# SSD scan output: y computed channel-major straight into PSUM, with the y copy, the PE transposes and their semaphores removed

A Trainium2 kernel in raw Bass, reviewed for correctness before it was run.

## The reference

~~~python
import math
import jax, jax.numpy as jnp
from jax import lax
import numpy as np
D_MODEL = 1024
BATCH = 1
SEQ = 256
DEPTH = 2
ATT_HEADS = 8
ATT_HEAD_DIM = 64
ATT_V_DIM = 2 * ATT_HEAD_DIM
ROPE_DIM = ATT_HEAD_DIM // 4
ROPE_THETA = 500000.0
Q_BLOCK = 128
SSM_INNER = 2 * D_MODEL
SSM_HEAD_DIM = 64
SSM_HEADS = SSM_INNER // SSM_HEAD_DIM
SSM_GROUPS = 8
SSM_STATE = 128
SSM_CONV = 5
SSM_CHUNK = 128
DT_MIN = 0.001
DT_MAX = 0.1
PEER_HEADS = 8
PEER_KEYS = 128
PEER_EXPERTS = PEER_KEYS * PEER_KEYS
PEER_KEY_DIM = 256
PEER_HALF = PEER_KEY_DIM // 2
PEER_TOPK = 16
PEER_BLOCK = 128
RMS_EPS = 1e-6
Q_COLS = ATT_HEADS * 2 * ATT_HEAD_DIM
K_COLS = ATT_HEADS * 2 * ATT_HEAD_DIM
V_COLS = ATT_HEADS * ATT_V_DIM
Z_COLS = SSM_INNER
XBC_COLS = SSM_INNER + 2 * SSM_GROUPS * SSM_STATE
DT_COLS = 2 * SSM_HEADS
GATE_COLS = 2 * D_MODEL
IN_COLS = Q_COLS + K_COLS + V_COLS + Z_COLS + XBC_COLS + DT_COLS + GATE_COLS
SPLIT_POINTS = (Q_COLS,
                Q_COLS + K_COLS,
                Q_COLS + K_COLS + V_COLS,
                Q_COLS + K_COLS + V_COLS + Z_COLS,
                Q_COLS + K_COLS + V_COLS + Z_COLS + XBC_COLS,
                Q_COLS + K_COLS + V_COLS + Z_COLS + XBC_COLS + DT_COLS)
kernel_name = "hybrid_diffattn_ssd_peer_encoder"
def rmsnorm(x, g):
    xf = x.astype(jnp.float32)
    y = xf * lax.rsqrt(jnp.mean(xf * xf, axis=-1, keepdims=True) + RMS_EPS)
    return y.astype(x.dtype) * g
def rotary_tables(positions, dtype):
    inv_freq = ROPE_THETA ** (-jnp.arange(0, ROPE_DIM, 2, dtype=jnp.float32) / ROPE_DIM)
    ang = positions.astype(jnp.float32)[..., None] * inv_freq
    cos = jnp.cos(ang)[:, :, None, None, :].astype(dtype)
    sin = jnp.sin(ang)[:, :, None, None, :].astype(dtype)
    return cos, sin
def partial_rotary(t, cos, sin):
    half = ROPE_DIM // 2
    r1, r2, rest = t[..., :half], t[..., half:ROPE_DIM], t[..., ROPE_DIM:]
    return jnp.concatenate([r1 * cos - r2 * sin, r2 * cos + r1 * sin, rest], axis=-1)
def diff_attention(q, k, v, lam):
    b, s, h, _, d = q.shape
    scale = d ** -0.5
    nq = s // Q_BLOCK
    qb = q.reshape(b, nq, Q_BLOCK, h, 2, d).transpose(1, 0, 2, 3, 4, 5)
    def block(qblk):
        sc = jnp.einsum('bqhcd,bkhcd->bhcqk', qblk, k).astype(jnp.float32) * scale
        p = jax.nn.softmax(sc, axis=-1)
        w = p[:, :, 0] - lam * p[:, :, 1]
        return jnp.einsum('bhqk,bkhe->bqhe', w.astype(v.dtype), v)
    out = lax.map(block, qb)
    return out.transpose(1, 0, 2, 3, 4).reshape(b, s, h, 2 * d)
def centred_dwconv(u, w, bias):
    width, ch = w.shape
    out = lax.conv_general_dilated(
        u, w[:, None, :].astype(u.dtype), window_strides=(1,),
        padding=[(width // 2, width // 2)],
        dimension_numbers=('NWC', 'WIO', 'NWC'), feature_group_count=ch)
    return out + bias
def segsum(a):
    t = a.shape[-1]
    cs = jnp.cumsum(a, axis=-1)
    diff = cs[..., :, None] - cs[..., None, :]
    mask = jnp.tril(jnp.ones((t, t), dtype=bool))
    return jnp.where(mask, diff, -jnp.inf)
def ssd_scan(x, dt, a_neg, bm, cm):
    b, l, h, p = x.shape
    g, n = bm.shape[-2:]
    r = h // g
    c = l // SSM_CHUNK
    q = SSM_CHUNK
    xs = (x.astype(jnp.float32) * dt[..., None]).reshape(b, c, q, g, r, p)
    a = (dt * a_neg).reshape(b, c, q, g, r).transpose(0, 3, 4, 1, 2)
    bc = bm.reshape(b, c, q, g, n)
    cc = cm.reshape(b, c, q, g, n)
    a_cs = jnp.cumsum(a, axis=-1)
    decay_in = jnp.exp(segsum(a))
    cb = jnp.einsum('bclgn,bcsgn->bgcls', cc, bc)
    y_diag = jnp.einsum('bgrcls,bcsgrp->bclgrp', cb[:, :, None] * decay_in, xs)
    decay_states = jnp.exp(a_cs[..., -1:] - a_cs).transpose(0, 3, 4, 1, 2)
    states = jnp.einsum('bclgn,bclgrp->bcgrpn', bc, xs * decay_states[..., None])
    chunk_a = jnp.pad(a_cs[..., -1], ((0, 0), (0, 0), (0, 0), (1, 0)))
    decay_chunk = jnp.exp(segsum(chunk_a))
    states0 = jnp.concatenate([jnp.zeros_like(states[:, :1]), states], axis=1)
    entry = jnp.einsum('bgrzc,bcgrpn->bzgrpn', decay_chunk, states0)[:, :-1]
    decay_out = jnp.exp(a_cs).transpose(0, 3, 4, 1, 2)
    y_off = jnp.einsum('bclgn,bcgrpn->bclgrp', cc, entry) * decay_out[..., None]
    return (y_diag + y_off).reshape(b, l, h, p).astype(x.dtype)
def mamba2_bidir(z, xbc, dt_raw, conv_w, conv_b, dt_bias, a_log, d_skip, norm_g):
    b, s, _ = z.shape
    xbc = jax.nn.silu(centred_dwconv(xbc, conv_w, conv_b))
    xs, bm, cm = jnp.split(xbc, [SSM_INNER, SSM_INNER + SSM_GROUPS * SSM_STATE], axis=-1)
    xs = xs.reshape(b, s, SSM_HEADS, SSM_HEAD_DIM)
    bm = bm.reshape(b, s, SSM_GROUPS, SSM_STATE)
    cm = cm.reshape(b, s, SSM_GROUPS, SSM_STATE)
    dt = jax.nn.softplus(dt_raw.astype(jnp.float32).reshape(b, s, 2, SSM_HEADS)
                         + dt_bias.astype(jnp.float32))
    a_neg = -jnp.exp(a_log.astype(jnp.float32))
    y_fwd = ssd_scan(xs, dt[:, :, 0], a_neg[0], bm, cm)
    y_bwd = ssd_scan(xs[:, ::-1], dt[:, ::-1, 1], a_neg[1], bm[:, ::-1], cm[:, ::-1])[:, ::-1]
    y = (y_fwd + y_bwd + d_skip[:, None] * xs).reshape(b, s, SSM_INNER)
    return rmsnorm(y * jax.nn.silu(z), norm_g)
def peer_ffn(h, wq, keys, u_tab, v_tab):
    b, s, d = h.shape
    qry = (h @ wq).reshape(b, s, PEER_HEADS, 2, PEER_HALF)
    sc = jnp.einsum('bshcd,hckd->bshck', qry, keys).astype(jnp.float32)
    v1, i1 = lax.top_k(sc[..., 0, :], PEER_TOPK)
    v2, i2 = lax.top_k(sc[..., 1, :], PEER_TOPK)
    cand = (v1[..., :, None] + v2[..., None, :]).reshape(b, s, PEER_HEADS, PEER_TOPK * PEER_TOPK)
    cand_idx = (i1[..., :, None] * PEER_KEYS + i2[..., None, :]).reshape(b, s, PEER_HEADS, PEER_TOPK * PEER_TOPK)
    best, pos = lax.top_k(cand, PEER_TOPK)
    idx = jnp.take_along_axis(cand_idx, pos, axis=-1)
    gate = jax.nn.softmax(best, axis=-1)
    nb = s // PEER_BLOCK
    hk = PEER_HEADS * PEER_TOPK
    hb = h.reshape(b, nb, PEER_BLOCK, d).transpose(1, 0, 2, 3)
    ib = idx.reshape(b, nb, PEER_BLOCK, hk).transpose(1, 0, 2, 3)
    gb = gate.reshape(b, nb, PEER_BLOCK, hk).transpose(1, 0, 2, 3)
    def expert_block(args):
        hx, ix, gx = args
        u = jnp.take(u_tab, ix, axis=0)
        act = jax.nn.gelu(jnp.einsum('btkd,btd->btk', u, hx).astype(jnp.float32), approximate=False)
        wgt = (act * gx).astype(hx.dtype)
        return jnp.einsum('btk,btkd->btd', wgt, jnp.take(v_tab, ix, axis=0))
    out = lax.map(expert_block, (hb, ib, gb))
    return out.transpose(1, 0, 2, 3).reshape(b, s, d)
def setup_inputs(seed: int = 0) -> dict:
    key = jax.random.key(seed)
    ks = jax.random.split(key, 24)
    f32 = jnp.float32
    def nrm(k, shape, scale):
        return jax.random.normal(k, shape, f32) * scale
    def gain(k, shape):
        return 1.0 + 0.02 * jax.random.normal(k, shape, f32)
    x = nrm(ks[0], (BATCH, SEQ, D_MODEL), 1.0)
    offsets = jax.random.randint(ks[1], (BATCH, 1), 0, 4096, dtype=jnp.int32)
    positions = offsets + jnp.arange(SEQ, dtype=jnp.int32)[None, :]
    norm1_g = gain(ks[2], (DEPTH, D_MODEL))
    w_in = nrm(ks[3], (DEPTH, D_MODEL, IN_COLS), D_MODEL ** -0.5)
    gate_b = nrm(ks[4], (DEPTH, GATE_COLS), 0.01)
    diff_lam = nrm(ks[5], (DEPTH, 4, ATT_HEAD_DIM), 0.1)
    subln_g = gain(ks[6], (DEPTH, ATT_V_DIM))
    w_att_br = nrm(ks[7], (DEPTH, V_COLS, D_MODEL), V_COLS ** -0.5)
    conv_w = nrm(ks[8], (DEPTH, SSM_CONV, XBC_COLS), SSM_CONV ** -0.5)
    conv_b = nrm(ks[9], (DEPTH, XBC_COLS), 0.01)
    u = jax.random.uniform(ks[10], (DEPTH, 2, SSM_HEADS), f32)
    dt0 = jnp.exp(u * (math.log(DT_MAX) - math.log(DT_MIN)) + math.log(DT_MIN))
    dt_bias = dt0 + jnp.log(-jnp.expm1(-dt0))
    a_log = jnp.log(jax.random.uniform(ks[11], (DEPTH, 2, SSM_HEADS), f32, 1.0, 16.0))
    d_skip = gain(ks[12], (DEPTH, SSM_HEADS))
    ssm_norm_g = gain(ks[13], (DEPTH, SSM_INNER))
    w_ssm_br = nrm(ks[14], (DEPTH, SSM_INNER, D_MODEL), SSM_INNER ** -0.5)
    w_out = nrm(ks[15], (DEPTH, D_MODEL, D_MODEL), D_MODEL ** -0.5)
    norm2_g = gain(ks[16], (DEPTH, D_MODEL))
    peer_wq = nrm(ks[17], (DEPTH, D_MODEL, PEER_HEADS * PEER_KEY_DIM), D_MODEL ** -0.5)
    peer_keys = nrm(ks[18], (DEPTH, PEER_HEADS, 2, PEER_KEYS, PEER_HALF), PEER_HALF ** -0.5)
    peer_u = nrm(ks[19], (DEPTH, PEER_EXPERTS, D_MODEL), D_MODEL ** -0.5)
    peer_v = nrm(ks[20], (DEPTH, PEER_EXPERTS, D_MODEL), PEER_TOPK ** -0.5)
    final_g = gain(ks[21], (D_MODEL,))
    return {"x": x, "positions": positions, "norm1_g": norm1_g, "w_in": w_in,
            "gate_b": gate_b, "diff_lam": diff_lam, "subln_g": subln_g,
            "w_att_br": w_att_br, "conv_w": conv_w, "conv_b": conv_b,
            "dt_bias": dt_bias, "a_log": a_log, "d_skip": d_skip,
            "ssm_norm_g": ssm_norm_g, "w_ssm_br": w_ssm_br, "w_out": w_out,
            "norm2_g": norm2_g, "peer_wq": peer_wq, "peer_keys": peer_keys,
            "peer_u": peer_u, "peer_v": peer_v, "final_g": final_g}
def reference(x, positions, norm1_g, w_in, gate_b, diff_lam, subln_g, w_att_br,
              conv_w, conv_b, dt_bias, a_log, d_skip, ssm_norm_g, w_ssm_br, w_out,
              norm2_g, peer_wq, peer_keys, peer_u, peer_v, final_g):
    b, s, _ = x.shape
    cos, sin = rotary_tables(positions, x.dtype)
    for l in range(DEPTH):
        lam_init = 0.8 - 0.6 * math.exp(-0.3 * l)
        h = rmsnorm(x, norm1_g[l])
        proj = h @ w_in[l]
        q, k, v, z, xbc, dt_raw, gate_logits = jnp.split(proj, SPLIT_POINTS, axis=-1)
        q = partial_rotary(q.reshape(b, s, ATT_HEADS, 2, ATT_HEAD_DIM), cos, sin)
        k = partial_rotary(k.reshape(b, s, ATT_HEADS, 2, ATT_HEAD_DIM), cos, sin)
        v = v.reshape(b, s, ATT_HEADS, ATT_V_DIM)
        lp = diff_lam[l].astype(jnp.float32)
        lam = jnp.exp(jnp.sum(lp[0] * lp[1])) - jnp.exp(jnp.sum(lp[2] * lp[3])) + lam_init
        att = rmsnorm(diff_attention(q, k, v, lam), subln_g[l]) * (1.0 - lam_init)
        a_out = att.reshape(b, s, V_COLS) @ w_att_br[l]
        m = mamba2_bidir(z, xbc, dt_raw, conv_w[l], conv_b[l], dt_bias[l], a_log[l],
                         d_skip[l], ssm_norm_g[l])
        m_out = m @ w_ssm_br[l]
        g_att, g_ssm = jnp.split(jax.nn.sigmoid(gate_logits + gate_b[l]), 2, axis=-1)
        x = x + (g_att * a_out + g_ssm * m_out) @ w_out[l]
        x = x + peer_ffn(rmsnorm(x, norm2_g[l]), peer_wq[l], peer_keys[l], peer_u[l], peer_v[l])
    return rmsnorm(x, final_g)
_drawn_inputs = setup_inputs
def setup_inputs(seed=0):
    import zlib
    import numpy as np
    out = dict(_drawn_inputs(seed))
    spreads = {}
    factors = {'gate_b': 6.085,
     'subln_g': 7.981,
     'conv_b': 3.12,
     'd_skip': 14.338,
     'ssm_norm_g': 7.365,
     'final_g': 7.59,
     'norm2_g': 4.767}
    for name, (base, spread) in spreads.items():
        noise = np.random.default_rng([zlib.crc32(name.encode()), seed]).standard_normal(out[name].shape)
        drawn = base * np.exp(spread * noise) if base else spread * noise
        out[name] = __import__('jax').numpy.asarray(drawn.astype(out[name].dtype))
    for name, factor in factors.items():
        out[name] = (out[name] * factor).astype(out[name].dtype)
    return out
~~~

## The kernel before

This version passed the check below.

Parts that the change does not touch are left out, as marked.

~~~python
import math
from contextlib import ExitStack
import numpy as np
import concourse.bass as bass
from concourse import mybir
F32 = mybir.dt.float32
U32 = mybir.dt.uint32
I32 = mybir.dt.int32
ALU = mybir.AluOpType
ACT = mybir.ActivationFunctionType
AX = mybir.AxisListType
DEPTH, SEQ, DM = 2, 256, 1024
P = 128
TB = SEQ // P
KD = DM // P
HEADS, HD, VD = 8, 64, 128
ROPE = HD // 4
THETA = 500000.0
INNER, SH, SP_, GROUPS, STATE, CONV = 2048, 32, 64, 8, 128, 5
HPG = SH // GROUPS
XT = INNER // P
NXBC = (INNER + 2 * GROUPS * STATE) // P
PH, PK, TOPK = 8, 128, 16
EXPERTS = PK * PK
SLOTS = PH * TOPK
EPS = 1e-6
NEG = -3.0e38
C_QK, C_V, C_XBC, C_GATT, C_ATT, C_Z, C_GSSM, C_SSM, C_OUT, C_WQ, CHUNKS = 0, 4, 6, 14, 16, 18, 22, 24, 28, 30, 34
M_QK, M_V, M_XBC, M_GATT, M_ATT, M_Z, M_GSSM, M_NORM2, M_ROUTE, FILLS = 4, 12, 16, 32, 36, 40, 48, 52, 56, 72
ROUTE_FILLS = [("q", 0), ("q", 1), ("q", 2), ("s", 0, 0), ("s", 0, 1), ("q", 3), ("q", 4), ("s", 1, 0), ("s", 1, 1),
               ("q", 5), ("q", 6), ("s", 2, 0), ("s", 2, 1), ("q", 7), ("s", 3, 0), ("s", 3, 1)]
PARAM_SIZES = [("n1g", KD), ("n2g", KD), ("sng", XT), ("cw", NXBC * CONV), ("cb", NXBC), ("gb", 2 * KD),
               ("sub", 1), ("dsk", XT), ("dtb", 2 * SH), ("alog", 2 * SH), ("lam", 4 * HD), ("laminit", 1), ("row0", 1)]
PARAM = {}
FILL = {f: M_ROUTE + i for i, f in enumerate(ROUTE_FILLS)}
PARTS = PH // 2
# ... lines 37 to 40 left out
NPAR = _at
CONST_SIZES = [("ident", P), ("tri_le", P), ("tri_ge", P), ("ones", P), ("prot", P), ("iota", TOPK), ("freq", 1)]
CONST = {}
# ... lines 44 to 47 left out
NCONST = _at
PAIR = 2
RING_PAIRS = 6
RING = PAIR * RING_PAIRS
BLOCK_PAIRS = SLOTS // PAIR
PART_PAIRS = BLOCK_PAIRS // (PH // 2)
LAYER_PAIRS = TB * BLOCK_PAIRS
LOG_TERMS = [1.0 / (2 * k + 1) for k in range(8, 0, -1)]
# ... lines 56 to 72 left out
def encoder_kernel(nc, x, positions, consts, params, w_stream, w_dt, keys_t, norm2_rows, final_row,
                   peer_uv, out):
    with ExitStack() as ctx:
# ... lines 76 to 105 left out
        ossq = fixed("ossq", [P, TB * HEADS])
        def const(name):
            return cst[:, CONST[name][0]:CONST[name][1]]
        def param(name, i=0, n=None):
            a = PARAM[name][0] + i
            return par[:, a:(PARAM[name][1] if n is None else a + n)]
        ident, tri_le, tri_ge, ones = const("ident"), const("tri_le"), const("tri_ge"), const("ones")
        arena = base[0]
        at = arena
        xbc, at = place(at, "xbc", [P, NXBC, SEQ])
        qk, at = place(at, "qk", [P, 2 * HEADS, SEQ])
        x_fwd, _ = place(at - 2 * HEADS * SEQ * 4, "x_fwd", [P, TB, INNER])
        attT, _ = place(at, "attT", [P, KD, SEQ])
        x_bwd, _ = place(at, "x_bwd", [P, TB, INNER])
        v_tok, at = place(at + KD * SEQ * 4, "v_tok", [P, TB, DM])
        zT, at = place(at, "zT", [P, XT, SEQ])
        gateT, at = place(at, "gateT", [P, 2 * KD, SEQ])
        temps = at
        m_mat, at = place(at, "m_mat", [P, 2, 6, HPG, P])
        cbm, at = place(at, "cbm", [P, 2, 6, P])
        a_tri, at = place(at, "a_tri", [P, 4, HPG, P])
        y_grp, at = place(at, "y_grp", [P, 2, TB, HPG * SP_])
        dt_v, at = place(at, "dt_v", [P, TB, 2 * SH])
        a_v, at = place(at, "a_v", [P, TB, 2 * SH])
        f_col, at = place(at, "f_col", [P, TB, 2 * SH])
        off_b, at = place(at, "off_b", [P, 2 * SH])
        sp, at2 = place(temps + 16384, "sp", [P, 6, TB * 2 * SH])
        c_tmp, at2 = place(at2, "c_tmp", [P, 2, 2, SEQ])
        xn, _ = place(temps, "xn", [P, TB, DM])
        rot_tmp, at2 = place(at2, "rot_tmp", [P, 2, SEQ])
        e_buf, a3 = place(temps, "e_buf", [P, 2, 2, TB, SEQ])
        wT, a3 = place(a3, "wT", [P, 2, TB, SEQ])
        o_sq, a3 = place(temps, "o_sq", [P, TB * HEADS, VD])
        s_tmp, a3 = place(temps, "s_tmp", [P, 4, SEQ])
        y_sq2, _ = place(temps, "y_sq2", [P, 2, 2, SEQ])
        r_bc, _ = place(temps + 8192, "r_bc", [P, SEQ])
        trig, _ = place(temps, "trig", [P, 4, SEQ])
        pos_i, _ = place(temps + 8192, "pos_i", [P, SEQ], I32)
        o_view = a_tri[:].rearrange("p t r l -> p (t r l)").rearrange("p (b h e) -> p b h e", b=TB, h=HEADS)
        at = arena
        ring, after_ring = place(at, "ring", [P, RING, 2 * DM])
        qryT, at = place(at + 8 * 2 * DM * 4, "qryT", [P, 2 * PH, SEQ])
        keys, at = place(at, "keys", [P, 2 * PH, PK])
# ... lines 149 to 168 left out
        bank = [ctx.enter_context(nc.psum_tensor(f"bank{i}", [P, 512], F32)) for i in range(8)]
        def two(b):
            return bank[b][:].rearrange("p (j t) -> p j t", j=2)
        def once(name):
            return ctx.enter_context(nc.semaphore(name))
# ... lines 174 to 206 left out
        w_turned = sem("w_turned", HEADS)
        wT_ready = sem("wT_ready", HEADS)
        av_done = sem("av_done", HEADS)
        o_copied = sem("o_copied", HEADS)
        oms_ready = sem("oms_ready", 1)
        orms_ready = sem("orms_ready", 1)
        att_normed = sem("att_normed", 1)
        mix_full = sem("mix_full", 4 + 4 + 4)
        mix_empty = sem("mix_empty", 4 + 4 + 4)
        xt_full = sem("xt_full", 8)
        xt_empty = sem("xt_empty", 8)
        atri_ready = sem("atri_ready", 4 * GROUPS)
        f_done = sem("f_done", 4 * GROUPS)
        cb_done = sem("cb_done", GROUPS)
        diff_ready = sem("diff_ready", 4 * GROUPS)
        offexp_done = sem("offexp_done", 2 * GROUPS)
        cboff_copied = sem("cboff_copied", GROUPS)
        cb_masked = sem("cb_masked", GROUPS)
        dec_exp = sem("dec_exp", 4 * GROUPS)
        m_ready = sem("m_ready", GROUPS)
        y_done = sem("y_done", GROUPS)
        y_copied = sem("y_copied", GROUPS)
        y_turned = sem("y_turned", GROUPS)
        yz_ready = sem("yz_ready", GROUPS)
        ysq_ready = sem("ysq_ready", XT // 2)
        ysq_used = sem("ysq_used", XT // 2)
        yms_ready = sem("yms_ready", 1)
        yrms_ready = sem("yrms_ready", 1)
        m_scaled = sem("m_scaled", 1)
        peer_loaded = sem("peer_loaded", 32)
        h2_ready = sem("h2_ready", 1)
        best_shift = sem("best_shift", TB * PARTS)
        best_exp = sem("best_exp", TB * PARTS)
        gate_ready = sem("gate_ready", TB * PARTS)
        experts_ready = sem("experts_ready", TB * PARTS)
        gathered = [once(f"gathered{q}") for q in range(RING_PAIRS)]
        dots_done = sem("dots_done", LAYER_PAIRS)
        gelu_done = sem("gelu_done", LAYER_PAIRS)
        wgt_ready = sem("wgt_ready", LAYER_PAIRS)
        diag_ready = sem("diag_ready", LAYER_PAIRS)
        pair_used = sem("pair_used", LAYER_PAIRS)
        acc_begun = sem("acc_begun", TB)
        dve_step = sem("dve_step", DVE_STEPS)
        out_ready = once("out_ready")
# ... lines 251 to 270 left out
        def _(pe):
# ... lines 272 to 274 left out
            for L in range(DEPTH):
                def chunk_wait(c):
                    pe.wait_ge(chunk_loaded[c % 2].sem, chunk_loaded[c % 2].at(L, 16 * (c // 2 + 1)))
                def turn_normed(u):
                    wait(xn_ready, u + 1, L)
                    for j in range(4):
                        for k in (2 * j, 2 * j + 1):
                            for b in range(TB):
                                ins = pe.transpose(two(j)[:, k % 2, b * P:(b + 1) * P],
                                                   xn[:, b, k * P:(k + 1) * P], ident)
                        ins.then_inc(bank_full.sem, 1)
                def project(slot, rhs, b0, full, ks=KD, tiles=4, free=lambda j: None):
                    w = w_ring[:, slot, :].rearrange("p (k n) -> p k n", k=ks)
                    for j in range(tiles):
                        if j % 2 == 0:
                            free(j // 2)
                        for k in range(ks):
                            ins = pe.matmul(two(b0 + j // 2)[:, j % 2, :], w[:, k, j * P:(j + 1) * P],
                                            rhs(k), start=(k == 0), stop=(k == ks - 1))
                            if j == 0 and k == 0:
# ... lines 295 to 297 left out
                def half(c, u, m):
# ... lines 299 to 302 left out
                    for j in (2 * u, 2 * u + 1):
                        for k in range(KD):
                            ins = pe.matmul(two(m % 2)[:, j % 2, :], w[:, k, j * P:(j + 1) * P], hT[:, k, :],
                                            start=(k == 0), stop=(k == KD - 1))
                            if j == 0 and k == 0:
# ... lines 308 to 384 left out
                for j in range(4):
                    for h in (2 * j, 2 * j + 1):
                        for b in range(TB):
                            ins = pe.transpose(two(4 + j)[:, h % 2, b * P:(b + 1) * P], o_view[:, b, h, :], ident)
                    ins.then_inc(bank_full.sem, 1)
                wait(bank_empty, M_ATT + 4, L)
# ... lines 391 to 394 left out
                def turn_x(i):
# ... lines 396 to 398 left out
                    for j in range(4):
                        ins = pe.transpose(bank[4 + i % 4][:, j * P:(j + 1) * P], xbc[:, 4 * c + j, b * P:(b + 1) * P],
                                           ident)
                    ins.then_inc(xt_full.sem, 1)
                def decay(g, t):
# ... lines 404 to 412 left out
                def c_times_b(g):
# ... lines 414 to 416 left out
                    for s in range(TB):
                        ins = pe.matmul(two(4)[:, s, :], xbc[:, XT + g, s * P:(s + 1) * P], xbc[:, XT + GROUPS + g, :],
                                        start=True, stop=True)
                    ins.then_inc(cb_done.sem, 1)
# ... lines 421 to 427 left out
                half(C_Z, 1, M_Z + 1)
                decay(0, 0)
                decay(0, 1)
                decay(0, 2)
                decay(0, 3)
                wait(xt_empty, 8, L)
                c_times_b(0)
                beside = [C_Z + 1, C_Z + 2, C_Z + 3, C_GSSM, C_GSSM + 1]
                for g in range(GROUPS):
                    p = g % 2
                    if g + 1 < GROUPS:
                        decay(g + 1, 0)
                        decay(g + 1, 1)
                    if g < len(beside):
                        half(beside[g], 0, M_Z + 2 + 2 * g)
                    if g + 1 < GROUPS:
                        decay(g + 1, 2)
                        decay(g + 1, 3)
                        c_times_b(g + 1)
                    pe.wait_ge(m_ready.sem, m_ready.at(L, g + 1))
                    if g >= 2:
                        pe.wait_ge(y_copied.sem, y_copied.at(L, g - 1))
                    for l in range(TB):
                        terms = [(0, 0, x_fwd), (2, 0, x_bwd), (5, 1, x_bwd)] if l == 0 else \
                                [(1, 1, x_fwd), (3, 1, x_bwd), (4, 0, x_fwd)]
                        for r in range(HPG):
                            h = HPG * g + r
                            col = l * HPG * SP_ + r * SP_
                            for n, (t, s, xs) in enumerate(terms):
                                ins = pe.matmul(bank[5 + p][:, col:col + SP_], m_mat[:, p, t, r, :],
                                                xs[:, s, h * SP_:(h + 1) * SP_], start=(n == 0), stop=(n == 2))
                    ins.then_inc(y_done.sem, 1)
                    if g < len(beside):
                        half(beside[g], 1, M_Z + 3 + 2 * g)
                    pe.wait_ge(y_copied.sem, y_copied.at(L, g + 1))
                    if g >= 1:
                        wait(yz_ready, g, L)
                    for j in range(2):
                        for l in range(TB):
                            ins = pe.transpose(two(7)[:, j, l * P:(l + 1) * P], y_grp[:, p, l, j * P:(j + 1) * P], ident)
                    ins.then_inc(y_turned.sem, 1)
                for i in range(XT // 2):
                    wait(ysq_ready, i + 1, L)
                    for u in range(2):
                        ins = pe.matmul(bank[4][:, 0:SEQ], ones, y_sq2[:, i % 2, u, :],
                                        start=(i == 0 and u == 0), stop=(i == XT // 2 - 1 and u == 1))
                    ins.then_inc(ysq_used.sem, 1)
                wait(m_scaled, 1, L)
                wait(bank_empty, M_GSSM + 4, L)
                for c in range(4):
                    chunk_wait(C_SSM + c)
                    project(c % 2, lambda k: zT[:, k, :], c, mix_full, ks=XT, tiles=2)
                wait(mix_empty, 8, L)
                for c in range(2):
                    chunk_wait(C_OUT + c)
                    w = w_ring[:, c, :].rearrange("p (k n) -> p k n", k=KD)
                    for b in range(TB):
                        for k in range(KD):
                            ins = pe.matmul(bank[2 * c + b][:], gateT[:, k, b * P:(b + 1) * P], w[:, k, :],
                                            start=(k == 0), stop=(k == KD - 1))
                            if b == 0 and k == 0:
                                ins.then_inc(chunk_begun.sem, 1)
# ... lines 490 to 492 left out
                for kind, i, *block_of in ROUTE_FILLS:
                    if kind == "q":
# ... lines 495 to 499 left out
                        for j in (2 * u, 2 * u + 1):
                            for k in range(KD):
                                ins = pe.matmul(two(i % 2)[:, j % 2, :], w[:, k, j * P:(j + 1) * P], hT[:, k, :],
                                                start=(k == 0), stop=(k == KD - 1))
                                if j == 0 and k == 0:
# ... lines 505 to 517 left out
                for b in range(TB):
                    b0 = 4 + 2 * b
                    for n in range(2):
                        ins = pe.matmul(bank[b0 + n][:], ident, x_tok[:, b, n * 512:(n + 1) * 512], start=True,
                                        stop=False, skip_group_check=True)
                    ins.then_inc(acc_begun.sem, 1)
# ... lines 524 to 534 left out
        def _(act):
# ... lines 536 to 543 left out
            def gained(m0, gain, L):
                for j in range(4):
                    wait(bank_full, m0 + j + 1, L)
                    for k in (2 * j, 2 * j + 1):
                        ins = act.activation(hT[:, k, :], two(j)[:, k % 2, :], ACT.Copy, scale=param(gain, k, 1))
                    ins.then_inc(bank_empty.sem, 1)
            act.wait_ge(setup_loaded, 80)
# ... lines 551 to 554 left out
            for L in range(DEPTH):
# ... lines 556 to 560 left out
                for i in range(8):
                    wait(bank_full, M_QK + i + 1, L)
                    act.activation(qk[:, 2 * i:2 * i + 2, :], two(i % 2), ACT.Copy).then_inc(bank_empty.sem, 1)
                for i in range(4):
                    c, b = divmod(i, 2)
                    wait(bank_full, M_V + i + 1, L)
                    act.activation(v_tok[:, b, c * 512:(c + 1) * 512], bank[i % 2][:], ACT.Copy).then_inc(bank_empty.sem, 1)
                wait(lam_in, 1, L)
                act.activation(lam2[:], lam2[:], ACT.Exp).then_inc(lam_exp.sem, 1)
# ... lines 570 to 573 left out
                def exps(h):
# ... lines 575 to 578 left out
                    for c in range(2):
                        for b in range(TB):
                            ins = act.activation(e_buf[:, p, c, b, :], two(2 + c)[:, b, :], ACT.Exp,
                                                 bias=nb[:, p, c, b:b + 1], scale=HD ** -0.5,
                                                 accum_out=sums[:, p, c, b:b + 1])
                    ins.then_inc(exp_done.sem, 1)
                def raw(j):
                    wait(bank_full, M_XBC + j + 1, L)
                    act.activation(xbc[:, 2 * j:2 * j + 2, :], two(j % 2), ACT.Copy).then_inc(bank_empty.sem, 1)
                def silu(j):
                    wait(conv_taps, CONV * (j + 1), L)
                    act.activation(xbc[:, 2 * j:2 * j + 2, :], c_tmp[:, j % 2], ACT.Silu).then_inc(xbc_ready.sem, 1)
                exps(0)
                for h in range(HEADS):
# ... lines 593 to 599 left out
                    if h >= 2:
                        wait(av_done, h - 1, L)
                    act.activation(wT[:, p], two(4 + p), ACT.Copy).then_inc(wT_ready.sem, 1)
                    raw(2 * h + 1)
                    silu(2 * h)
                silu(2 * HEADS - 1)
                def gate(m, tile):
                    wait(bank_full, m + 1, L)
                    for j in range(2):
                        ins = act.activation(gateT[:, tile + j, :], two(m % 2)[:, j, :], ACT.Sigmoid,
                                             bias=param("gb", tile + j, 1))
                    ins.then_inc(bank_empty.sem, 1)
                gate(M_GATT, 0)
                wait(oms_ready, 1, L)
                act.activation(ossq[:], ossq[:], ACT.Sqrt).then_inc(orms_ready.sem, 1)
                for i in range(1, 4):
                    gate(M_GATT + i, 2 * i)
                for j in range(4):
                    wait(bank_full, M_ATT + j + 1, L)
                    act.activation(attT[:, 2 * j:2 * j + 2, :], two(4 + j), ACT.Copy, scale=subg[:, 0:1])\
                        .then_inc(bank_empty.sem, 1)
                def aside(m):
                    if m >= M_GSSM:
                        gate(m, KD + 2 * (m - M_GSSM))
                        return
                    i = m - M_Z
                    wait(bank_full, m + 1, L)
                    act.activation(zT[:, 2 * i:2 * i + 2, :], two(i % 2), ACT.Silu).then_inc(bank_empty.sem, 1)
                def copy_y(g):
                    act.wait_ge(y_done.sem, y_done.at(L, g + 1))
                    if g >= 2:
                        wait(y_turned, g - 1, L)
                    act.activation(y_grp[:, g % 2], bank[5 + g % 2][:].rearrange("p (l n) -> p l n", l=TB), ACT.Copy)\
                        .then_inc(y_copied.sem, 1)
                def block_exps(g, ts):
                    for t in ts:
                        wait(diff_ready, 4 * g + t + 1, L)
                        act.activation(m_mat[:, g % 2, t], m_mat[:, g % 2, t], ACT.Exp).then_inc(dec_exp.sem, 1)
                def cross_exps(g, t):
                    src, col = (1, HPG * g) if t == 4 else (2, SH + HPG * g)
                    if g >= 2 and t == 4:
                        act.wait_ge(y_done.sem, y_done.at(L, g - 1))
                    wait(diff_ready, 4 * g + src + 1, L)
                    for r in range(HPG):
                        ins = act.activation(m_mat[:, g % 2, t, r, :], bank[2 + src % 2][:, r * P:(r + 1) * P], ACT.Exp,
                                             bias=off_b[:, col + r:col + r + 1])
                    ins.then_inc(offexp_done.sem, 1)
                def cross_cb(g):
                    wait(cb_masked, g + 1, L)
                    if g >= 2:
                        act.wait_ge(m_ready.sem, m_ready.at(L, g - 1))
                    act.activation(cbm[:, g % 2, 4:6, :], bank[4][:, P:3 * P].rearrange("p (t l) -> p t l", t=2), ACT.Copy)\
                        .then_inc(cboff_copied.sem, 1)
                aside(M_Z)
                aside(M_Z + 1)
                cross_exps(0, 4)
                block_exps(0, (0, 1))
                cross_exps(0, 5)
                block_exps(0, (2, 3))
                cross_cb(0)
                for g in range(GROUPS):
                    if g + 1 < GROUPS:
                        cross_exps(g + 1, 4)
                        block_exps(g + 1, (0, 1))
                    if g < 5:
                        aside(M_Z + 2 + 2 * g)
                    if g + 1 < GROUPS:
                        cross_exps(g + 1, 5)
                        block_exps(g + 1, (2, 3))
                        cross_cb(g + 1)
                    copy_y(g)
                    if g < 5:
                        aside(M_Z + 3 + 2 * g)
                for i in range(XT // 2):
                    wait(yz_ready, min(GROUPS, i + 1), L)
                    if i >= 2:
                        wait(ysq_used, i - 1, L)
                    act.activation(y_sq2[:, i % 2], zT[:, 2 * i:2 * i + 2, :], ACT.Square).then_inc(ysq_ready.sem, 1)
                wait(yms_ready, 1, L)
                act.activation(r_bc[:], r_bc[:], ACT.Sqrt).then_inc(yrms_ready.sem, 1)
                wait(mix_empty, 12, L)
                act.dma_start(keys[:], keys_t[L].rearrange("p (t k) -> p t k", k=PK))\
                    .then_inc(peer_loaded.sem, 16)
                act.dma_start(g2row[:], norm2_rows[L:L + 1].broadcast_to([P, DM])).then_inc(peer_loaded.sem, 16)
                squares(1, L)
                gained(M_NORM2, "n2g", L)
                wait(h2_ready, 1, L)
                for kind, i, *block_of in ROUTE_FILLS:
                    if kind == "q":
                        wait(bank_full, FILL["q", i] + 1, L)
                        act.activation(qryT[:, 2 * i:2 * i + 2, :], two(i % 2), ACT.Copy).then_inc(bank_empty.sem, 1)
                    else:
                        b = block_of[0]
                        wait(bank_full, FILL["s", i, b] + 1, L)
                        act.activation(sc[:, b, 4 * i:4 * i + 4, :], bank[2 + b][:].rearrange("p (t k) -> p t k", k=PK),
                                       ACT.Copy).then_inc(bank_empty.sem, 1)
                def gate_exp(p):
                    b, c = divmod(p, PARTS)
# ... lines 698 to 700 left out
                def weigh(p, i):
# ... lines 702 to 710 left out
                    for s in range(PAIR):
                        ins = act.activation(wgt[:, b, j + s:j + s + 1], gel[:, b, j + s:j + s + 1], ACT.Copy,
                                             scale=gates[:, j + s:j + s + 1])
                    ins.then_inc(wgt_ready.sem, 1)
# ... lines 715 to 717 left out
                    for s in range(PAIR):
                        ins = act.activation(diag[:, PAIR * (m % 2) + s, :], ident, ACT.Copy,
                                             scale=wgt[:, b, j + s:j + s + 1])
                    ins.then_inc(diag_ready.sem, 1)
# ... lines 722 to 731 left out
        def _(dve):
# ... lines 733 to 740 left out
            MAGIC = 1.5 * 2.0 ** 23
# ... lines 742 to 746 left out
            for side, quarter in ((2, 0.0), (3, 0.25)):
                trig_do(dve.tensor_scalar(trig[:, 1, :], trig[:, 0, :], 1.0 / (2 * math.pi), quarter, ALU.mult, ALU.add))
                trig_do(dve.tensor_scalar(trig[:, 1, :], trig[:, 1, :], MAGIC, None, ALU.add))
                trig_do(dve.tensor_scalar(trig[:, 1, :], trig[:, 1, :], -MAGIC, None, ALU.add))
                for n, t in enumerate((T1, T2, T3)):
                    trig_do(dve.scalar_tensor_tensor(out=trig[:, side, :], in0=trig[:, 1, :], scalar=-t,
                                                     in1=trig[:, 0 if n == 0 else side, :], op0=ALU.mult, op1=ALU.add))
                if quarter:
                    trig_do(dve.tensor_scalar(trig[:, side, :], trig[:, side, :], math.pi / 2, None, ALU.add))
                trig_do(dve.tensor_scalar(trig[:, side, :], trig[:, side, :], 3.1415925, -3.1415925, ALU.min, ALU.max))
            dve.nop().then_inc(trig_ready, 1)
            dve.nop().then_inc(x_ready.sem, 1)
            for L in range(DEPTH):
# ... lines 760 to 763 left out
                def normed(u):
                    wait(sq_done, u + 1, L)
                    dve.tensor_scalar(rms[:], ssq[:], 1.0 / DM, EPS, ALU.mult, ALU.add).then_inc(ms_ready.sem, 1)
                    wait(rms_ready, u + 1, L)
                    step(dve.reciprocal(rstd[:], rms[:]))
# ... lines 769 to 776 left out
                step(dve.tensor_tensor(lamp[:], lam4[:, :, 0, :], lam4[:, :, 1, :], ALU.mult))
                dve.tensor_reduce(lam2[:], lamp[:], AX.X, ALU.add).then_inc(lam_in.sem, 1)
                step(dve.tensor_scalar(subg[:], param("laminit"), -1.0, 1.0, ALU.mult, ALU.add))
                step(dve.tensor_tensor(subg[:], subg[:], param("sub"), ALU.mult))
# ... lines 781 to 784 left out
                for i in range(HEADS):
# ... lines 786 to 790 left out
                    step(dve.tensor_tensor(pair, pair, bc(cos_t[:], 1, 2), ALU.mult))
                    dve.tensor_tensor(pair, pair, rot_tmp[:], ALU.add).then_inc(rot_empty.sem, 1)
                wait(dt_proj, 1, L)
                dve.tensor_tensor(sp[:, 0, :].rearrange("p (b n) -> p b n", b=TB),
                                  bank[3][:, 0:2 * 2 * SH].rearrange("p (b n) -> p b n", b=TB),
                                  bc(param("dtb"), 1, TB), ALU.add).then_inc(dt_abs_in.sem, 1)
                wait(dt_act, 2, L)
                step(dve.tensor_scalar(sp[:, 2, :], sp[:, 1, :], 2.0, None, ALU.add))
# ... lines 799 to 821 left out
                def convolve(j):
                    wait(bank_empty, M_XBC + j + 1, L)
                    for n, tap in enumerate((2, 0, 1, 3, 4)):
                        lo, hi = max(0, 2 - tap), SEQ - max(0, tap - 2)
                        for v in range(2):
# ... lines 827 to 832 left out
                            else:
                                ins = dve.scalar_tensor_tensor(out=dst, in0=src, scalar=w, in1=dst,
                                                               op0=ALU.mult, op1=ALU.add)
                        ins.then_inc(conv_taps.sem, 1)
                        if n < CONV - 1:
                            wait(conv_taps, CONV * j + n + 1, L)
                def weights(h):
# ... lines 840 to 847 left out
                    for b in range(TB):
                        ins = dve.scalar_tensor_tensor(out=e_buf[:, p, 0, b, :], in0=e_buf[:, p, 1, b, :],
                                                       scalar=rec[:, p, 1, b:b + 1], in1=e_buf[:, p, 0, b, :],
                                                       op0=ALU.mult, op1=ALU.add)
                    ins.then_inc(w_ready.sem, 1)
                def copy_o(h):
# ... lines 854 to 868 left out
                step(dve.tensor_tensor(o_sq[:], o16, o16, ALU.mult))
                step(dve.tensor_reduce(ossq[:], o_sq[:], AX.X, ALU.add))
                dve.tensor_scalar(ossq[:], ossq[:], 1.0 / VD, EPS, ALU.mult, ALU.add).then_inc(oms_ready.sem, 1)
                wait(orms_ready, 1, L)
                step(dve.reciprocal(ossq[:], ossq[:]))
# ... lines 874 to 880 left out
                for i in range(4):
                    dve.wait_ge(mix_full.sem, mix_full.at(L, i + 1))
                    g = gateT[:, 2 * i:2 * i + 2, :]
                    dve.tensor_tensor(g, two(i), g, ALU.mult).then_inc(mix_empty.sem, 1)
                for i in range(8):
                    b, c = divmod(i, 4)
                    wait(xt_full, i + 1, L)
                    for d, xs in enumerate((x_fwd, x_bwd)):
                        ins = dve.tensor_tensor(xs[:, b, c * 512:(c + 1) * 512].rearrange("p (h n) -> p h n", n=SP_),
                                                bank[4 + i % 4][:].rearrange("p (h n) -> p h n", n=SP_),
                                                bc(dt_v[:, b, d * SH + 8 * c:d * SH + 8 * c + 8], 2, SP_), ALU.mult)
                    ins.then_inc(xt_empty.sem, 1)
                blocks = bank[4][:].rearrange("p (a l) -> p a l", l=P)
                def differences(g, ts):
                    p = g % 2
                    if g >= 2 and ts[0] == 0:
                        dve.wait_ge(y_done.sem, y_done.at(L, g - 1))
                    for t in ts:
                        d, b = divmod(t, 2)
                        wait(f_done, 4 * g + t + 1, L)
                        for r in range(HPG):
                            col = d * SH + HPG * g + r
                            ins = dve.tensor_scalar(m_mat[:, p, t, r, :], bank[2 + t % 2][:, r * P:(r + 1) * P],
                                                    f_col[:, b, col:col + 1], 0.0, ALU.subtract, ALU.min)
                        ins.then_inc(diff_ready.sem, 1)
                def decay_times_cb(g):
                    p = g % 2
                    wait(cb_done, g + 1, L)
                    dve.tensor_tensor(cbm[:, p, 0:2, :], blocks[:, 0:4:3, :], bc(tri_le, 1, 2), ALU.mult)
                    dve.tensor_tensor(cbm[:, p, 2:4, :], blocks[:, 0:4:3, :], bc(tri_ge, 1, 2), ALU.mult)\
                        .then_inc(cb_masked.sem, 1)
                    wait(cb_masked, g + 1, L)
                    for t in range(4):
                        wait(dec_exp, 4 * g + t + 1, L)
                        dve.tensor_tensor(m_mat[:, p, t], m_mat[:, p, t], bc(cbm[:, p, t, :], 1, HPG), ALU.mult)
                    wait(offexp_done, 2 * g + 2, L)
                    wait(cboff_copied, g + 1, L)
                    dve.tensor_tensor(m_mat[:, p, 4:6], m_mat[:, p, 4:6], bc(cbm[:, p, 4:6, :], 2, HPG), ALU.mult)\
                        .then_inc(m_ready.sem, 1)
                def skip_and_gate(g):
                    wait(y_turned, g + 1, L)
                    for j in range(2):
                        t = 2 * g + j
                        ins = dve.scalar_tensor_tensor(out=xbc[:, t, :], in0=xbc[:, t, :], scalar=param("dsk", t, 1),
                                                       in1=two(7)[:, j, :], op0=ALU.mult, op1=ALU.add)
                    step(ins)
                    wait(bank_empty, M_Z + g + 1, L)
                    zs = zT[:, 2 * g:2 * g + 2, :]
                    dve.tensor_tensor(zs, zs, xbc[:, 2 * g:2 * g + 2, :], ALU.mult).then_inc(yz_ready.sem, 1)
                differences(0, (0, 1))
                differences(0, (2, 3))
                decay_times_cb(0)
                for g in range(GROUPS):
                    if g + 1 < GROUPS:
                        differences(g + 1, (0, 1))
                    if g >= 1:
                        skip_and_gate(g - 1)
                    if g + 1 < GROUPS:
                        differences(g + 1, (2, 3))
                        decay_times_cb(g + 1)
                skip_and_gate(GROUPS - 1)
                wait(yz_ready, GROUPS, L)
                for t in range(XT):
                    wait(ysq_ready, t // 2 + 1, L)
                    ins = dve.tensor_scalar(zT[:, t, :], zT[:, t, :], param("sng", t, 1), None, ALU.mult)
                ins.then_inc(m_scaled.sem, 1)
                wait(ysq_used, XT // 2, L)
                dve.tensor_scalar(r_bc[:], bank[4][:, 0:SEQ], 1.0 / INNER, EPS, ALU.mult, ALU.add)\
                    .then_inc(yms_ready.sem, 1)
                wait(yrms_ready, 1, L)
# ... lines 951 to 953 left out
                for i in range(4):
                    dve.wait_ge(mix_full.sem, mix_full.at(L, 4 + i + 1))
                    step(dve.tensor_tensor(s_tmp[:, 0:2, :], two(i), gateT[:, KD + 2 * i:KD + 2 * i + 2, :], ALU.mult))
                    g = gateT[:, 2 * i:2 * i + 2, :]
                    dve.tensor_tensor(g, g, s_tmp[:, 0:2, :], ALU.add).then_inc(mix_empty.sem, 1)
                    wait(mix_empty, 4 + i + 1, L)
                for i in range(4):
                    c, b = divmod(i, 2)
                    dve.wait_ge(mix_full.sem, mix_full.at(L, 8 + i + 1))
                    xs = x_tok[:, b, c * 512:(c + 1) * 512]
                    dve.tensor_tensor(xs, bank[i][:], xs, ALU.add).then_inc(mix_empty.sem, 1)
                normed(1)
                wait(peer_loaded, 32, L)
                wait(xn_ready, 2, L)
                dve.tensor_tensor(h2[:], xn[:], bc(g2row[:], 1, TB), ALU.mult).then_inc(h2_ready.sem, 1)
                def route(p):
# ... lines 970 to 998 left out
                    v4 = vals[:, b, 4 * c:4 * c + 4].rearrange("p (h c) k -> p h c k", c=2)
                    st.do(dve.tensor_tensor(cand[:], bc(v4[:, :, 0, :], 3, TOPK), bc(v4[:, :, 1, :], 2, TOPK), ALU.add))
                    yield
                    st.wait()
# ... lines 1003 to 1099 left out
            dve.wait_ge(sq_done.sem, sq_done.at(DEPTH, 1))
            dve.tensor_scalar(rms[:], ssq[:], 1.0 / DM, EPS, ALU.mult, ALU.add).then_inc(ms_ready.sem, 1)
            dve.wait_ge(rms_ready.sem, rms_ready.at(DEPTH, 1))
            dve.reciprocal(rstd[:], rms[:]).then_inc(fin_step, 1)
# ... lines 1104 to 1140 left out
DVE_STEPS = 257
# ... lines 1142 to 1168 left out
def kernel(x, positions, norm1_g, w_in, gate_b, diff_lam, subln_g, w_att_br, conv_w, conv_b, dt_bias, a_log, d_skip,
# ... lines 1170 to 1205 left out
    for name, v in arrays.items():
        v = np.ascontiguousarray(v)
        maps[f"in_{name}"] = v
        ins.append(nc.dram_tensor(f"in_{name}", v.shape, mybir.dt.from_np(v.dtype), kind="ExternalInput").ap())
    out = nc.dram_tensor("out", (1, SEQ, DM), F32, kind="ExternalOutput").ap()
# ... lines 1211 to 1214 left out
~~~

## The change

The per-group SSM output used to be computed token-major, copied to SBUF by ScalarE and transposed on TensorE before the skip and gate step. The new version swaps the matmul operands, so that `xs` is stationary and `m_mat` moving. Two heads fill the lower and upper 64 partitions of a channel tile, and VectorE reads the result directly from banks 5 and 6. The buffer `y_grp`, the semaphores `y_copied` and `y_turned`, eight `copy_y` activations and 32 transposes per layer go away, and `yz_ready` now guards reuse of the two banks.

~~~diff
--- before.py
+++ after.py
@@ -123,9 +123,8 @@
         temps = at
         m_mat, at = place(at, "m_mat", [P, 2, 6, HPG, P])
         cbm, at = place(at, "cbm", [P, 2, 6, P])
         a_tri, at = place(at, "a_tri", [P, 4, HPG, P])
-        y_grp, at = place(at, "y_grp", [P, 2, TB, HPG * SP_])
         dt_v, at = place(at, "dt_v", [P, TB, 2 * SH])
         a_v, at = place(at, "a_v", [P, TB, 2 * SH])
         f_col, at = place(at, "f_col", [P, TB, 2 * SH])
         off_b, at = place(at, "off_b", [P, 2 * SH])
@@ -224,10 +223,8 @@
         cb_masked = sem("cb_masked", GROUPS)
         dec_exp = sem("dec_exp", 4 * GROUPS)
         m_ready = sem("m_ready", GROUPS)
         y_done = sem("y_done", GROUPS)
-        y_copied = sem("y_copied", GROUPS)
-        y_turned = sem("y_turned", GROUPS)
         yz_ready = sem("yz_ready", GROUPS)
         ysq_ready = sem("ysq_ready", XT // 2)
         ysq_used = sem("ysq_used", XT // 2)
         yms_ready = sem("yms_ready", 1)
@@ -445,28 +442,23 @@
                         decay(g + 1, 3)
                         c_times_b(g + 1)
                     pe.wait_ge(m_ready.sem, m_ready.at(L, g + 1))
                     if g >= 2:
-                        pe.wait_ge(y_copied.sem, y_copied.at(L, g - 1))
+                        pe.wait_ge(yz_ready.sem, yz_ready.at(L, g - 1))
                     for l in range(TB):
                         terms = [(0, 0, x_fwd), (2, 0, x_bwd), (5, 1, x_bwd)] if l == 0 else \
                                 [(1, 1, x_fwd), (3, 1, x_bwd), (4, 0, x_fwd)]
-                        for r in range(HPG):
-                            h = HPG * g + r
-                            col = l * HPG * SP_ + r * SP_
+                        for j in range(2):
                             for n, (t, s, xs) in enumerate(terms):
-                                ins = pe.matmul(bank[5 + p][:, col:col + SP_], m_mat[:, p, t, r, :],
-                                                xs[:, s, h * SP_:(h + 1) * SP_], start=(n == 0), stop=(n == 2))
+                                for u in range(2):
+                                    r = 2 * j + u
+                                    h = HPG * g + r
+                                    ins = pe.matmul(two(5 + p)[u * SP_:(u + 1) * SP_, j, l * P:(l + 1) * P],
+                                                    xs[:, s, h * SP_:(h + 1) * SP_], m_mat[:, p, t, r, :],
+                                                    start=(n == 0), stop=(n == 2))
                     ins.then_inc(y_done.sem, 1)
                     if g < len(beside):
                         half(beside[g], 1, M_Z + 3 + 2 * g)
-                    pe.wait_ge(y_copied.sem, y_copied.at(L, g + 1))
-                    if g >= 1:
-                        wait(yz_ready, g, L)
-                    for j in range(2):
-                        for l in range(TB):
-                            ins = pe.transpose(two(7)[:, j, l * P:(l + 1) * P], y_grp[:, p, l, j * P:(j + 1) * P], ident)
-                    ins.then_inc(y_turned.sem, 1)
                 for i in range(XT // 2):
                     wait(ysq_ready, i + 1, L)
                     for u in range(2):
                         ins = pe.matmul(bank[4][:, 0:SEQ], ones, y_sq2[:, i % 2, u, :],
@@ -624,14 +616,8 @@
                         return
                     i = m - M_Z
                     wait(bank_full, m + 1, L)
                     act.activation(zT[:, 2 * i:2 * i + 2, :], two(i % 2), ACT.Silu).then_inc(bank_empty.sem, 1)
-                def copy_y(g):
-                    act.wait_ge(y_done.sem, y_done.at(L, g + 1))
-                    if g >= 2:
-                        wait(y_turned, g - 1, L)
-                    act.activation(y_grp[:, g % 2], bank[5 + g % 2][:].rearrange("p (l n) -> p l n", l=TB), ACT.Copy)\
-                        .then_inc(y_copied.sem, 1)
                 def block_exps(g, ts):
                     for t in ts:
                         wait(diff_ready, 4 * g + t + 1, L)
                         act.activation(m_mat[:, g % 2, t], m_mat[:, g % 2, t], ACT.Exp).then_inc(dec_exp.sem, 1)
@@ -666,9 +652,8 @@
                     if g + 1 < GROUPS:
                         cross_exps(g + 1, 5)
                         block_exps(g + 1, (2, 3))
                         cross_cb(g + 1)
-                    copy_y(g)
                     if g < 5:
                         aside(M_Z + 3 + 2 * g)
                 for i in range(XT // 2):
                     wait(yz_ready, min(GROUPS, i + 1), L)
@@ -917,13 +902,13 @@
                     wait(cboff_copied, g + 1, L)
                     dve.tensor_tensor(m_mat[:, p, 4:6], m_mat[:, p, 4:6], bc(cbm[:, p, 4:6, :], 2, HPG), ALU.mult)\
                         .then_inc(m_ready.sem, 1)
                 def skip_and_gate(g):
-                    wait(y_turned, g + 1, L)
+                    dve.wait_ge(y_done.sem, y_done.at(L, g + 1))
                     for j in range(2):
                         t = 2 * g + j
                         ins = dve.scalar_tensor_tensor(out=xbc[:, t, :], in0=xbc[:, t, :], scalar=param("dsk", t, 1),
-                                                       in1=two(7)[:, j, :], op0=ALU.mult, op1=ALU.add)
+                                                       in1=two(5 + g % 2)[:, j, :], op0=ALU.mult, op1=ALU.add)
                     step(ins)
                     wait(bank_empty, M_Z + g + 1, L)
                     zs = zT[:, 2 * g:2 * g + 2, :]
                     dve.tensor_tensor(zs, zs, xbc[:, 2 * g:2 * g + 2, :], ALU.mult).then_inc(yz_ready.sem, 1)
~~~

## The check

The check is the build for the chip, then a run in the instruction-level simulator with its race detector on. The run must end, and the outputs must be finite and agree with the reference within bounds. The ways it can end:

A. it passes
B. a data race: two accesses to the same memory (SBUF, PSUM or DRAM) that nothing orders, a PSUM bank conflict among them
C. a semaphore race: a wait that different increments can meet, or an increment or clear that is not ordered with a wait and can change what the wait sees
D. deadlock or hang: instructions wait on each other for ever, whether the build finds the cycle, the simulator stops, or the run times out
E. NaN or inf turns up in an output or on the way
F. wrong values: finite, but they differ from the reference by more than the check allows
G. a read of memory that was never written or still holds another tile's data, or an access out of bounds
H. the build refuses the kernel: no space, an operand or instruction that the hardware rules do not allow, or a check of the builder such as low-precision accumulation
I. the chip stops the program with an error

## The review, before the run

**Most doubtful: what the removed `copy_y(g)` ordered on ScalarE.** `copy_y(7)` waited `y_done.at(L, 8)` just before the Square loop. That made every later ScalarE write follow all y matmuls. The Square loop writes `y_sq2`, placed at `temps`, which is also where `m_mat` starts.

- One `m_mat[:, p, t]` is 4·128·4 = 2048 bytes per partition. `y_sq2[:, 0]` is 2·256·4 = 2048 bytes, so it lies exactly on `m_mat[:, 0, 0]`, and `y_sq2[:, 1]` lies on `m_mat[:, 0, 1]`.
- Parity 0 was last used by group 6. TensorE reads `m_mat[:, 0, 0]` and `m_mat[:, 0, 1]` in y(6), which ends with `y_done` = 7.
- Square i=0 waits only `yz_ready` ≥ 1, because of `min(GROUPS, i + 1)`. Square i=1 waits only for 2. `ysq_used` is waited on from i=2.
- Earlier ScalarE waits do not cover y(6). `cross_exps(7, 4)` waits `y_done` 6, which is group 5. The group-7 `diff_ready` waits lead back to `decay(7, t)`, and `cb_masked` 8 leads back to `c_times_b(7)`. TensorE issues both before y(6) in trip g=6.
- VectorE adds nothing. Before it masks group 7 it has run `skip_and_gate(5)`, which waits `y_done` 6. `skip_and_gate(6)` comes later, in trip g=7, and `cb_masked` 8 does not depend on it.
- The last `aside` is at g=4, so the g=7 trip of the ScalarE loop is now empty.

Nothing therefore orders the y(6) reads of `m_mat[:, 0, 0]` before the ScalarE write of `y_sq2[:, 0]`. The same holds for t=1 and `y_sq2[:, 1]`. The overlap is plausible in time too, because y(6) is 24 fp32 matmuls that may start right after `c_times_b(7)`.

**PSUM banks 5 and 6.** TensorE writes `two(5 + p)` and VectorE reads `two(5 + g % 2)` after `y_done` g+1. Reuse at g≥2 waits `yz_ready` g-1, which `skip_and_gate(g-2)` raises after both PSUM reads. First use follows `wait(xt_empty, 8, L)`. The next users, the later accumulators, follow `m_scaled`. Safe.

**Accumulation groups.** The u=0 and u=1 groups are open together in one bank, on partitions 0–63 and 64–127. The Trainium skill's PSUM page says that groups in different quadrants of a bank are independent. Within one half, each (l, j) chain of three finishes before the next `start`. A stricter group check is a small risk.

**Operand layout.** `xs` [128, 64] stationary and `m_mat` [128, 128] moving give [64, 128] = channel × token. Head 4g+2j+u lands in tile 2g+j, half u, which matches `xbc[:, 2g+j]` and `param("dsk", t, 1)`. The output starts at partition 0 or 64, both legal column tiles. Only one VectorE input is in PSUM.

**Semaphore counts.** `y_done` and `yz_ready` still rise 8 times per layer. No user of the removed semaphores is visible. `m_mat` reuse inside the group loop still has its `y_done` g-1 waits on ScalarE and VectorE.

**Deadlock.** y(g) needs `skip_and_gate(g-2)`, which VectorE reaches in trip g-1 after y(g-2) and `decay(g, 0..1)`. TensorE issues both of those earlier. No cycle.

**Layout shift.** `dt_v`, `a_v`, `f_col` and `off_b` move down 4096 bytes to `temps` + 38912. The visible `temps` overlays end at 25600 at the latest and `a_tri` ends at 38912. Safe.

**Bank 4.** The ysq matmuls follow the wait on `m_ready` 8, which follows `cb_masked` 8 and `cboff_copied` 8. Safe.

**Numerics.** The sums have the same terms in the same order, in fp32.

Chances: A 6%, B 87%, C 1%, D 1%, E 0.5%, F 1.5%, G 1%, H 1.5%, I 0.5%.

Forecast: B.

## The result

The version failed with a data race.

~~~text
RaceCondition: Single-core race (core 0)
WRITE(y_sq2_94) without proper synchronization with prior op READ(m_mat_79) which is PE instruction #1119, but this WRITE is only synchronized with PE instructions through #1118.
Prior Instruction I-1622 :  PE Matmult wait:S[yz_ready]>=5 out=[dt.float32@bank5_set:[[512, 64], [1, 128]]] in=[dt.float32@m_mat_79_set:[[6144, 128], [1, 128]], dt.float32@x_fwd_73_set+1536:[[4096, 128], [1, 64]]] start_tensor_calc=True stop_tensor_calc=False tile_size=(128, 64) tile_position=(0, 0) 
Current Instruction I-5560 : ACT Activation wait:S[yz_ready]>=1 out=[dt.float32@y_sq2_94_set:[[1024, 128], [1, 512]]] in=[dt.float32@zT_77_set:[[4096, 128], [1, 512]], 0, 1, 0] func=ActivationFunctionType.Square  update:S[ysq_ready]++1
~~~

## The repair

A later version passed the same check. Against the failing version:

~~~diff
--- before.py
+++ after.py
@@ -649,18 +649,19 @@
                         block_exps(g + 1, (0, 1))
                     if g < 5:
                         aside(M_Z + 2 + 2 * g)
                     if g + 1 < GROUPS:
                         cross_exps(g + 1, 5)
                         block_exps(g + 1, (2, 3))
                         cross_cb(g + 1)
                     if g < 5:
                         aside(M_Z + 3 + 2 * g)
+                act.wait_ge(y_done.sem, y_done.at(L, GROUPS - 1))
                 for i in range(XT // 2):
                     wait(yz_ready, min(GROUPS, i + 1), L)
                     if i >= 2:
                         wait(ysq_used, i - 1, L)
                     act.activation(y_sq2[:, i % 2], zT[:, 2 * i:2 * i + 2, :], ACT.Square).then_inc(ysq_ready.sem, 1)
                 wait(yms_ready, 1, L)
                 act.activation(r_bc[:], r_bc[:], ACT.Sqrt).then_inc(yrms_ready.sem, 1)
                 wait(mix_empty, 12, L)
                 act.dma_start(keys[:], keys_t[L].rearrange("p (t k) -> p t k", k=PK))\
~~~

## Why

**What was removed.** In the passing version, ScalarE ran `copy_y(g)` late in each trip, followed at most by an `aside`, and `copy_y` began with `act.wait_ge(y_done.sem, y_done.at(L, g + 1))`. Trip g=6 thus made ScalarE wait for the y matmuls of group 6, and trip g=7 for those of group 7. The change deleted `copy_y` because its data path was no longer needed. The waits inside it had also kept later ScalarE writes behind TensorE's reads of `m_mat`, and nothing took their place.

**Why that matters.** `m_mat` and `y_sq2` are both placed at `temps`. One `m_mat[:, p, t]` is 4·128·4 = 2048 bytes per partition, and one `y_sq2[:, i]` is 2·256·4 = 2048 bytes. So `y_sq2[:, 0]` covers `m_mat[:, 0, 0]` and `y_sq2[:, 1]` covers `m_mat[:, 0, 1]`. Parity 0 is last read by group 6.

**The reported pair.** The prior instruction reads `m_mat_79_set` at offset 0, writes `bank5` and waits `yz_ready` ≥ 5. Its other operand is `x_fwd` at +1536, which is head 1536/64 = 24 = 4·6 + 0. The wait is `yz_ready.at(L, g - 1)`, so g−1 = 5 and g = 6. It is the first matmul of y(6): l=0, j=0, t=0, u=0. The current instruction is the Square i=0, with `wait(yz_ready, min(GROUPS, i + 1), L)` giving 1 and output at `y_sq2` offset 0.

**Why nothing orders them.** `yz_ready` ≥ 1 proves that group 0 has been gated, with what precedes that, and y(6) is no part of it. ScalarE's last waits before the Square are in trip g=6:

- `cross_exps(7, 4)` waits for `y_done` 6, which is group 5.
- The `diff_ready` waits lead back to `decay(7, t)`.
- `cross_cb(7)` waits for `cb_masked` 8, which leads back to `c_times_b(7)`, and for `m_ready` 6, which leads back to `c_times_b(5)`.

TensorE issues all of these before y(6), and in trip g=7 ScalarE has no work. That fits the message: the write is synchronised through PE #1118 and the read is #1119. The numbering scheme is not shown, so tying #1118 to the last matmul of `c_times_b(7)` is an inference. The waits before y(6), `m_ready` 7 and `yz_ready` 5, are both raised by VectorE before `decay_times_cb(7)`, so y(6) and the Square can be live together.

By the same argument Square i=1 races with the reads of `m_mat[:, 0, 1]`. The printed message does not cover that pair. Square i=2 and later wait for `ysq_used`, which TensorE raises after y(7).

**The repair.** One line is added before the Square loop: `act.wait_ge(y_done.sem, y_done.at(L, GROUPS - 1))`. The increment sits on the last matmul of y(6), so at 7 every parity-0 read is finished. Group 7 need not be waited for: its parity 1 starts at 2·6·4·128·4/2 = 12288 bytes, while `y_sq2` ends at 4096. The wait stands before the loop and so covers i=0 and i=1. It cures the fault by a real ordering edge and does not merely quiet the checker. It cannot block, since y(6) depends on no Square. The repaired version passed.

The operand swap, the 64-partition output halves, the `yz_ready` guard on banks 5 and 6, and the removal of `y_grp` are all kept by the repair and are not themselves the fault.

**Not settled.** How often the Square would overtake the matmuls in time is not shown, nor whether the values would have gone wrong. That the report is from layer 0 follows from the small wait values if `at` accumulates over layers; its definition is left out.

## On a chip

Yes, it could do harm: if the Square lands first, y(6) multiplies with squares of the gated outputs in place of the decay weights and gives wrong numbers, with no error from the missing order itself. This rests on the code and on the Trainium skill's "Trainium Architecture — The Big Picture", which says that engines run in parallel and that unsynchronised access to the same memory is a real hazard. Whether the timing on a chip would hit the window was not run.

## The review in hindsight

The review named the fault, the pair of buffers and the letter. The deciding step was to ask what else the deleted `copy_y` had ordered: "That made every later ScalarE write follow all y matmuls." It then compared the byte ranges at `temps`, and followed the remaining group 7 waits on ScalarE back to TensorE instructions issued before y(6). It left out the `m_ready` 6 wait in `cross_cb(7)`, which does not reach y(6) either.

The tool's pair matches its first two bullets: `y_sq2[:, 0]` against the group 6 read of `m_mat[:, 0, 0]`. Its further claim about `y_sq2[:, 1]` rests on the same reasoning, though the printed report stops at the first pair.

It cited only `copy_y(7)` as the lost order. The deleted `copy_y(6)`, with its wait for `y_done` 7, already sufficed, and that value is exactly what the repair puts back. This is an omission and not an error. Its closed points on PSUM banks, operand layout, counts and deadlock are consistent with the repaired version passing with those lines unchanged.

## What to carry to other kernels

When a change deletes an instruction because its data is no longer needed, list the waits it carried and every later access on that engine that relied on them. Do this above all for buffers placed by hand over the same bytes: compare byte ranges, find the last reader of the old tenant, and trace the new tenant's first writes back to it. A wait on a semaphore that counts trips proves the trips counted and what was ordered before them, not later trips: `yz_ready` ≥ 1 says nothing of group 6.
